# A change to a kernel

A Trainium2 kernel in Tile. Each change is traced through the code before it is run; then its result is given, and at the end why.

## The inputs

From the reference program:

~~~python
D_MODEL = 1024
BATCH = 1
SEQ = 512
DEPTH = 1
DEC_BATCH = 8
DEC_SEQ = 1
PAST_LEN = 4096
PAGE_SIZE = 128
POOL_WINDOWS = (2, 4, 8, 16)
N_POOL_GROUPS = len(POOL_WINDOWS)
POOL_GROUP_DIM = D_MODEL // 8
POOL_DIM = N_POOL_GROUPS * POOL_GROUP_DIM
POOL_STATE = max(POOL_WINDOWS) - 1
SSD_HEAD_DIM = 64
SSD_HEADS = D_MODEL // SSD_HEAD_DIM
SSD_DIM = SSD_HEADS * SSD_HEAD_DIM
SSD_GROUPS = 2
SSD_STATE = 128
SSD_CONV = 4
SSD_CHUNK = 128
CONV_DIM = SSD_DIM + 2 * SSD_GROUPS * SSD_STATE
MIX_DIM = POOL_DIM + SSD_DIM
IN_DIM = POOL_DIM + SSD_DIM + CONV_DIM + SSD_HEADS
FFN_DIM = 2816
EPS = 1e-6
kernel_name = "hymba_pool_ssd_macaron_step"
_drawn_inputs = setup_inputs
def setup_inputs(seed: int = 0) -> dict:
    key = jax.random.key(seed)
    ks = jax.random.split(key, 24)
    f32 = jnp.float32
    nrm = lambda k, shape, s: jax.random.normal(k, shape, f32) * s
    gain = lambda k, shape: 1.0 + 0.05 * jax.random.normal(k, shape, f32)
    dt0 = jnp.exp(jax.random.uniform(ks[13], (DEPTH, SSD_HEADS), f32,
                                     np.log(1e-3).astype(np.float32), np.log(1e-1).astype(np.float32)))
    return {
        "x_prompt": nrm(ks[0], (BATCH, SEQ, D_MODEL), 1.0),
        "x_sample": nrm(ks[1], (DEC_BATCH, DEC_SEQ, D_MODEL), 1.0),
        "state_pool": nrm(ks[2], (DEPTH, DEC_BATCH, POOL_STATE, POOL_DIM), 1.0),
        "state_conv": nrm(ks[3], (DEPTH, DEC_BATCH, SSD_CONV - 1, CONV_DIM), 1.0),
        "state_ssm": nrm(ks[4], (DEPTH, DEC_BATCH, SSD_HEADS, SSD_HEAD_DIM, SSD_STATE), 0.1),
        "ffn1_norm": gain(ks[5], (DEPTH, D_MODEL)),
        "ffn1_w_gate": nrm(ks[6], (DEPTH, D_MODEL, FFN_DIM), D_MODEL ** -0.5),
        "ffn1_w_up": nrm(ks[7], (DEPTH, D_MODEL, FFN_DIM), D_MODEL ** -0.5),
        "ffn1_w_down": nrm(ks[8], (DEPTH, FFN_DIM, D_MODEL), FFN_DIM ** -0.5),
        "mix_norm": gain(ks[9], (DEPTH, D_MODEL)),
        "w_in": nrm(ks[10], (DEPTH, D_MODEL, IN_DIM), D_MODEL ** -0.5),
        "w_pool": nrm(ks[11], (DEPTH, N_POOL_GROUPS, POOL_GROUP_DIM, POOL_GROUP_DIM), POOL_GROUP_DIM ** -0.5),
        "pool_scale": gain(ks[12], (DEPTH, POOL_DIM)),
        "conv_w": nrm(ks[14], (DEPTH, SSD_CONV, CONV_DIM), SSD_CONV ** -0.5),
        "conv_b": nrm(ks[15], (DEPTH, CONV_DIM), 0.01),
        "dt_bias": dt0 + jnp.log(-jnp.expm1(-dt0)),
        "a_log": jnp.log(jax.random.uniform(ks[16], (DEPTH, SSD_HEADS), f32, 1.0, 16.0)),
        "d_skip": gain(ks[17], (DEPTH, SSD_HEADS)),
        "ssd_norm": gain(ks[18], (DEPTH, SSD_DIM)),
        "w_out": nrm(ks[19], (DEPTH, MIX_DIM, D_MODEL), MIX_DIM ** -0.5),
        "ffn2_norm": gain(ks[20], (DEPTH, D_MODEL)),
        "ffn2_w_gate": nrm(ks[21], (DEPTH, D_MODEL, FFN_DIM), D_MODEL ** -0.5),
        "ffn2_w_up": nrm(ks[22], (DEPTH, D_MODEL, FFN_DIM), D_MODEL ** -0.5),
        "ffn2_w_down": nrm(ks[23], (DEPTH, FFN_DIM, D_MODEL), FFN_DIM ** -0.5),
        "final_norm": gain(jax.random.fold_in(key, 99), (D_MODEL,)),
    }
def setup_inputs(seed=0):
    import zlib
    import numpy as np
    out = dict(_drawn_inputs(seed))
    spreads = {}
    factors = {'pool_scale': 3.169, 'conv_b': 3.067, 'd_skip': 2.942, 'ffn2_norm': 3.977}
    for name, (base, spread) in spreads.items():
        noise = np.random.default_rng([zlib.crc32(name.encode()), seed]).standard_normal(out[name].shape)
        drawn = base * np.exp(spread * noise) if base else spread * noise
        out[name] = __import__('jax').numpy.asarray(drawn.astype(out[name].dtype))
    for name, factor in factors.items():
        out[name] = (out[name] * factor).astype(out[name].dtype)
    return out
~~~

## The kernel

This version passes the check below. Parts that the changes do not touch are left out, as marked.

~~~python
from contextlib import ExitStack
import numpy as np
import concourse.bass as bass
import concourse.tile as tile
from concourse import mybir
from concourse._compat import with_exitstack
F32 = mybir.dt.float32
F32R = mybir.dt.float32r
AF = mybir.ActivationFunctionType
ALU = mybir.AluOpType
PSUM = bass.MemoryType.PSUM
DRAM = bass.MemoryType.DRAM
P = 128
D = 1024
SEQ = 512
NS = 8
NT = SEQ + NS
HB = NT // 2
HALVES = (slice(0, HB), slice(HB, NT))
KD = D // P
FFN = 2816
KF = FFN // P
EPS = 1e-6
NH = 16
CH = 128
NC = SEQ // CH
WINDOWS = (2, 4, 8, 16)
PAST = 15
NX = 8
CHUNKS = (8, 8, 6)
NG = 9
ON_ACT = 4
CONV_PLAN = (
    "b0 b1 d0 b2 b3 x0 x1 v0 d1 x2 x3 d2 X0 p0 y0 c0 A0 p1 x4 m0 x5 B0 c1 p2 m1 A1 x6 c2 p3 A2 B1 x7 "
    "c3 X1 m2 A3 B2 e0"
)
GATE_PLAN = (
    "s2 A4 z0 B3 z1 s2 m3 z2 s2 B4 z3 s2 A5 G0 z4 B5 A6 z5 s2 s2 z6 s2 A7 z7 B6 s2 o0 H0 o1 B7 G1 o2 "
    "o3 g0 g1 H1 g2 g3"
)
LAST_PLAN = "h0 h2 h1 n0 h3 n1 n2 n3"
SAMPLE_U = 3 + SEQ
LU = SAMPLE_U + 4 * NS
SAMPLE_P = PAST + SEQ
LP = SAMPLE_P + 16 * NS
VEC = {}
_o = 0
for _n, _w in (("ffn1_norm", KD), ("mix_norm", KD), ("ffn2_norm", KD), ("final_norm", KD), ("pool_scale", 4),
               ("conv_w", 48), ("conv_b", 12), ("ssd_norm", NX), ("d_skip", NX), ("a_log", NX)):
    VEC[_n] = _o
    _o += _w
NVEC = _o
@with_exitstack
def tile_trunk_step(ctx: ExitStack, tc: tile.TileContext, ins: dict, outs: dict):
    nc = tc.nc
    def pool(name, side, **kw):
        return tc.alloc_tile_pool(name=name, bufs=1, side=side, reuse_waits="tile", **kw)
    cst = ctx.enter_context(tc.tile_pool(name="cst", bufs=1, side="left"))
    act = ctx.enter_context(tc.tile_pool(name="act", bufs=1, side="left"))
    wp = ctx.enter_context(tc.tile_pool(name="wp", bufs=3, side="right"))
    tmp = ctx.enter_context(tc.tile_pool(name="tmp", bufs=3, side="right"))
    dr = ctx.enter_context(tc.tile_pool(name="dr", bufs=1, space=DRAM))
    ps = [None]
    def bank(name):
        return ps[0].tile([P, 512], F32, tag="ps", name=name)
    vx = act.tile([P, NVEC + KD * NT], F32, tag="h", name="h")
    vec = vx[:, :NVEC]
    h = vx[:, NVEC:].rearrange("p (d t) -> p d t", d=KD)
    def v(name, i, n=P):
        return vec[:n, VEC[name] + i : VEC[name] + i + 1]
    ones = cst.tile([P, P], F32, tag="ones", name="ones")
    nc.vector.memset(ones, 1.0)
    eps = cst.tile([P, 1], F32, tag="eps", name="eps")
    nc.vector.memset(eps, EPS)
    def raw_pair(name):
        return wp.tile([P, 2, 1024], F32, tag="raw", bufs=2, name=f"raw_{name}")
    half = []
    def raw_tile(name):
        if not half:
            t = raw_pair(name)
            half.extend([t[:, 1], t[:, 0]])
        return half.pop()
    def split(src, n, name, hp, nb, tags):
        hi, lo = (hp.tile([P, 1024], F32R, tag=t, bufs=nb, name=f"{t}_{name}")[:, :n] for t in tags)
        h, l = hi, lo
        if len(src.shape) == 3:
            h, l = (t.rearrange("p (j c) -> p j c", j=src.shape[1]) for t in (hi, lo))
        nc.scalar.copy(h, src)
        nc.vector.tensor_tensor(out=l, in0=src, in1=h.bitcast(F32), op=ALU.subtract)
        return hi, lo
    def load_unit(src, n, name):
        raw = raw_tile(name)[:, :n]
        nc.sync.dma_start(out=raw, in_=src)
        return split(raw, n, name, wp, 3, ("whi", "wlo"))
    def mm3(ps, whi, wlo, xhi, xlo, start, stop, **kw):
        nc.tensor.matmul(ps, whi, xhi, start=start, stop=False, **kw)
        nc.tensor.matmul(ps, whi, xlo, start=False, stop=False, **kw)
        nc.tensor.matmul(ps, wlo, xhi, start=False, stop=stop, **kw)
    def ws(w, k, m=P):
        return w[:, k * m : (k + 1) * m]
    def stat(name):
        return (act.tile([P, NT], F32, tag="acc", name=f"acc_{name}"),
                act.tile([P, NT], F32, tag="r", name=f"r_{name}"))
    def new_x(xp, name):
        xh = xp.tile([P, KD, NT], F32R, tag="xa", bufs=2, name=f"xh_{name}")
        xl = xp.tile([P, KD, NT], F32R, tag="xa", bufs=2, name=f"xl_{name}")
        return xh, xl, *stat(name)
    def prep(nx, norm, d, hs, name):
        xh, xl, acc, _ = nx
        g = v(norm, d)
        nc.scalar.activation(out=xh[:, d, hs], in_=h[:, d, hs], func=AF.Copy, scale=g)
        nc.vector.scalar_tensor_tensor(out=xl[:, d, hs], in0=h[:, d, hs], scalar=g, in1=xh[:, d, hs].bitcast(F32),
                                       op0=ALU.mult, op1=ALU.subtract)
        sumsq(acc, d, hs, name)
    def sumsq(acc, d, hs, name):
        n = hs.stop - hs.start
        if d == 0:
            nc.scalar.activation(out=acc[:, hs], in_=h[:, d, hs], func=AF.Square)
        else:
            sq = tmp.tile([P, HB], F32, tag="ta", name=f"sq_{name}_{d}")
            nc.scalar.activation(out=sq[:, :n], in_=h[:, d, hs], func=AF.Square)
            nc.vector.tensor_tensor(out=acc[:, hs], in0=acc[:, hs], in1=sq[:, :n], op=ALU.add)
    def squares(nx, wx, d, name):
        if d == 0:
            nc.scalar.activation(out=nx[2], in_=h[:, d], func=AF.Square)
            return
        sq = wx.tile([P, 2, HB], F32, tag="tg", bufs=2, name=f"sq_{name}_{d}").rearrange("p b t -> p (b t)")
        nc.scalar.activation(out=sq, in_=h[:, d], func=AF.Square)
        nc.vector.tensor_tensor(out=nx[2], in0=nx[2], in1=sq, op=ALU.add)
    def rstd(r, acc, hs, width, name):
        ps = bank(f"psr_{name}")[:, : hs.stop - hs.start]
        for k, sq in enumerate(acc):
            nc.tensor.matmul(ps, ones, sq, start=k == 0, stop=k == len(acc) - 1)
        nc.scalar.activation(out=r[:, hs], in_=ps, func=AF.Sqrt, bias=eps, scale=1.0 / width)
        nc.vector.reciprocal(out=r[:, hs], in_=r[:, hs])
    def rstds(nx, name):
        for b, hs in enumerate(HALVES):
            rstd(nx[3], [nx[2][:, hs]], hs, D, f"{name}{b}")
    def new_xt(xp, name):
        return (xp.tile([P, KD // 2, 7, HB], F32R, tag="xth", name=f"xth_{name}"),
                xp.tile([P, KD // 2, 7, HB], F32R, tag="xtl", name=f"xtl_{name}"), *stat(name))
    def scaled(gp, nb, norm, j, name):
        xg = gp.tile([P, 4, HB], F32, tag="g", bufs=nb, name=f"xg_{name}{j}")
        for d, out in ((j, xg[:, 0::3]), (j + KD // 2, xg[:, 1:3])):
            nc.scalar.activation(out=out, in_=h[:, d].rearrange("p (b t) -> p b t", b=2), func=AF.Copy,
                                 scale=v(norm, d))
        return xg
    def prep_pair(nx, gp, nb, xg, j, name):
        xth, xtl, _, _ = nx
        xd = gp.tile([P, 4, HB], F32, tag="g", bufs=nb, name=f"xd_{name}{j}")
        nc.vector.tensor_tensor(out=xd[:, 0:2], in0=xg[:, 0::2], in1=xg[:, 3:4].to_broadcast([P, 2, HB]),
                                op=ALU.subtract)
        nc.vector.scalar_tensor_tensor(out=xd[:, 2], in0=xd[:, 1], scalar=-1.0, in1=xg[:, 0], op0=ALU.mult,
                                       op1=ALU.subtract)
        nc.vector.scalar_tensor_tensor(out=xd[:, 3], in0=xd[:, 2], scalar=-1.0, in1=xg[:, 1], op0=ALU.mult,
                                       op1=ALU.subtract)
        for s, t in ((xg[:, 0:3], slice(0, 3)), (xd, slice(3, 7))):
            nc.scalar.copy(xth[:, j, t], s)
            nc.vector.tensor_tensor(out=xtl[:, j, t], in0=s, in1=xth[:, j, t].bitcast(F32), op=ALU.subtract)
    class Ffn:
        def __init__(self, nx, i, wx, gp, direct):
            self.nx, self.i, self.wx, self.gp, self.direct = nx, i, wx, gp, direct
            self.w, self.A, self.BE, self.ac, self.g, self.tg, self.raw, self.banks = ({} for _ in range(8))
        def plain_load(self, f, j=None):
            if f not in self.raw:
                self.raw[f] = raw_pair(f"{self.i}_{f}")
            src = ins[f"w{self.i}gu"]
            for u in range(2):
                if j is None:
                    nc.sync.dma_start(out=self.raw[f][:, u], in_=src[2 * f + u])
                    continue
                q = (t.rearrange("p (q c) -> p q c", q=2)[:, :, j * P : j * P + P]
                     for t in (self.raw[f][:, u], src[2 * f + u]))
                nc.sync.dma_start(out=next(q), in_=next(q))
        def plain(self, f, xg, j, us=(0, 1)):
            for u in us:
                if (f, u) not in self.banks:
                    n = f"P{self.i}_{f}{u}"
                    if f == 1 and u == 0:
                        bs = [ps[0].tile([P, 512], F32, tag="A", bufs=2, name=f"{n}{b}") for b in range(2)]
                    else:
                        t = ps[0].tile([P, 2, 512], F32, tag="BE", bufs=2, name=n)
                        bs = [t[:, 0], t[:, 1]]
                    self.banks[f, u] = bs
                for q in range(2):
                    for b, slot in enumerate(((0, 1), (3, 2))):
                        nc.tensor.matmul(self.banks[f, u][b][:, :HB], ws(self.raw[f][:, u], j + 4 * q), xg[:, slot[q]],
                                         start=j == q == 0, stop=j == 3 and q == 1, skip_group_check=True)
        def plain_out(self, f):
            tg = self.wx.tile([P, 2, HB], F32, tag="tg", bufs=2, name=f"tg{self.i}_{f}")
            g = self.g[f] = self.gp.tile([P, 2, 2, HB], F32R, tag="g", bufs=NG, name=f"g{self.i}_{f}")
            for b, hs in enumerate(HALVES):
                nc.vector.tensor_tensor(out=tg[:, b], in0=self.banks[f, 0][b][:, :HB], in1=self.nx[3][:, hs], op=ALU.mult)
            nc.scalar.activation(out=tg, in_=tg, func=AF.Silu)
            for b in range(2):
                nc.vector.scalar_tensor_tensor(out=tg[:, b], in0=self.banks[f, 1][b][:, :HB], scalar=-1.0, in1=tg[:, b],
                                               op0=ALU.mult, op1=ALU.mult)
            nc.scalar.copy(g[:, 0], tg)
            nc.vector.tensor_tensor(out=g[:, 1], in0=tg, in1=g[:, 0].bitcast(F32), op=ALU.subtract)
        def load(self, f):
# ... lines 201 to 206 left out
            s1 = wx.tile([P, 2, 512], F32, tag="sw", bufs=2, name=f"s1_{n}")
            s2 = wx.tile([P, 2, 512], F32, tag="sw", bufs=2, name=f"s2_{n}")
            up0 = raw[:, 1, :512].unsqueeze(1).to_broadcast([P, 2, 512])
            diag = bass.AP(up0.tensor, up0.offset - 1024, [up0.ap[0], (1536, 2), up0.ap[2]])
            nc.vector.tensor_tensor(out=s1, in0=diag, in1=up0, op=ALU.add)
            nc.vector.tensor_tensor(out=s2[:, 0], in0=s1[:, 1], in1=raw[:, 0, :512], op=ALU.add)
# ... lines 213 to 217 left out
        def product(self, f, p):
            js = range(KD // 2)
            if f not in self.A:
                self.load(f)
                n = f"{self.i}_{f}"
                self.A[f] = ps[0].tile([P, 512], F32, tag="A", bufs=2, name=f"A{n}")
                self.BE[f] = ps[0].tile([P, 2, 512], F32, tag="BE", bufs=2, name=f"BE{n}")
                self.ac[f] = [self.wx.tile([P, 2, HB], F32, tag="ac", bufs=3, name=f"ac{n}_{q}") for q in range(2)]
            slot, dst, opens = {1: (0, 0, True), 2: (1, 1, True), 5: (3, 2, True), 6: (5, 0, False),
                                3: (2, 2, False), 7: (4, 0, False), 4: (6, 0, False)}[p]
            out = self.A[f] if dst == 0 else self.BE[f][:, dst - 1]
            (whi, wlo), k0 = self.w[f][p]
            xth, xtl = self.nx[:2]
            for j in js:
                mm3(out[:, :HB], ws(whi, k0 + j), ws(wlo, k0 + j), xth[:, j, slot], xtl[:, j, slot], opens and j == 0,
                    j == KD // 2 - 1, skip_group_check=True)
            a, c = self.ac[f]
            keep = {1: a[:, 0], 6: a[:, 1], 7: c[:, 0], 5: c[:, 1]}.get(p)
            if keep is not None:
                nc.scalar.copy(keep, out[:, :HB])
            if p == 7:
                nc.vector.tensor_tensor(out=c[:, 0], in0=c[:, 0], in1=c[:, 1], op=ALU.add)
        def gates(self, f):
            tg = self.tg[f] = self.wx.tile([P, 2, HB], F32, tag="tg", bufs=2, name=f"tg{self.i}_{f}")
            nc.vector.tensor_tensor(out=tg, in0=self.BE[f][:, :, :HB], in1=self.ac[f][0], op=ALU.add)
            nc.vector.tensor_tensor(out=tg, in0=tg, in1=self.nx[3].rearrange("p (b t) -> p b t", b=2), op=ALU.mult)
            nc.scalar.activation(out=tg, in_=tg, func=AF.Silu)
            nc.vector.tensor_tensor(out=tg[:, 1], in0=self.ac[f][1][:, 0], in1=tg[:, 1], op=ALU.mult)
        def close(self, f):
            tg = self.tg[f]
            nc.vector.tensor_tensor(out=tg[:, 0], in0=self.A[f][:, :HB], in1=tg[:, 0], op=ALU.mult)
            g = self.g[f] = self.gp.tile([P, 2, 2, HB], F32R, tag="g", bufs=NG, name=f"g{self.i}_{f}")
            nc.scalar.copy(g[:, 0], tg)
            nc.vector.tensor_tensor(out=g[:, 1], in0=tg, in1=g[:, 0].bitcast(F32), op=ALU.subtract)
        def scales(self):
            rstds(self.nx, f"f{self.i}")
            self.rn = self.wx.tile([P, NT], F32, tag="rn", bufs=1, name=f"rn{self.i}")
            nc.vector.tensor_scalar(out=self.rn, in0=self.nx[3], scalar1=-0.5, scalar2=None, op0=ALU.mult)
        def rest(self, before, last_chunk):
            lo = 0
            for c, n in enumerate(CHUNKS):
                hi = lo + n
                last = hi == KF
# ... lines 261 to 272 left out
        def step(self, f):
            if f not in self.A:
                self.product(f, 1)
            if f - 1 not in self.g and f > self.direct:
                self.product(f - 1, 4)
                self.close(f - 1)
            for p in (5, 6, 3, 7, 2):
                self.product(f, p)
            self.gates(f)
        def down(self, c, lo, hi, after):
            n = hi - lo
            banks, units = {}, {}
            def part(d, ks):
                if d not in units:
                    units[d] = load_unit(ins[f"w{self.i}d"][d, :, lo * P : hi * P], n * P, f"{self.i}d{d}_{c}")
                    banks[d] = ps[0].tile([P, 2, 512], F32, tag="BE", bufs=2, name=f"dn{self.i}_{d}_{c}")
                wh, wl = units[d]
                for b in range(2):
                    for k in ks:
                        g = self.g[lo + k]
                        mm3(banks[d][:, b, :HB], ws(wh, k), ws(wl, k), g[:, 0, b], g[:, 1, b], k == 0, k == n - 1)
            def done(d):
                t = self.wx.tile([P, 2, HB], F32, tag="tg", bufs=2, name=f"td{self.i}_{d}_{c}")
                hd = h[:, d].rearrange("p (b t) -> p b t", b=2)
                nc.vector.tensor_tensor(out=t, in0=banks[d][:, :, :HB], in1=self.rn.rearrange("p (b t) -> p b t", b=2),
                                        op=ALU.mult)
                if after is None:
                    nc.vector.tensor_tensor(out=hd, in0=t, in1=hd, op=ALU.add)
                    return
                for b, hs in enumerate(HALVES):
                    nc.vector.tensor_tensor(out=h[:, d, hs], in0=t[:, b], in1=h[:, d, hs], op=ALU.add)
                    after(d, b, hs)
# ... lines 305 to 316 left out
    def ffn_psum(name):
        ps[0] = tc.alloc_tile_pool(name=name, bufs=2, space=PSUM, reuse_waits="tile")
# ... lines 319 to 324 left out
    for j in range(KD // 2):
        for d in (j, j + KD // 2):
            q = slice(NVEC + d * NT if d else 0, NVEC + (d + 1) * NT)
            nc.sync.dma_start(out=vx[:, q], in_=ins["x"][:, q])
        ffn1.plain_load(0, j)
# ... lines 330 to 345 left out
    def before1():
        xt1.release()
        xa.append(pool("xa", "left"))
    def after1(d, b, hs):
        if not nx2:
            nx2.append(new_x(xa[0], "mx"))
        prep(nx2[0], "mix_norm", d, hs, f"mx{d}{b}")
# ... lines 353 to 357 left out
    def open_f2():
        ps[0].release()
        ffn_psum("ppf2")
        f2["wx"], f2["xt"] = pool("wx2", "right"), pool("xt2", "right")
        f2["xg"] = pool("xg2", "right")
        f2["ffn"] = Ffn(new_xt(f2["xt"], "f2"), 2, f2["wx"], None, 1)
    def fin(d, b, hs):
        nx = f2["ffn"].nx
        if b:
            squares(nx, f2["wx"], d, "f2")
        j = d - KD // 2
        if j >= 0 and b:
            f2[j] = scaled(f2["xg"], 4, "ffn2_norm", j, "f2")
    def fill(j):
        if not j:
            f2["ffn"].plain_load(0)
        f2["ffn"].plain(0, f2[j], j)
        prep_pair(f2["ffn"].nx, f2["xg"], 4, f2[j], j, "f2")
    ps[0] = tc.alloc_tile_pool(name="ppm", bufs=8, space=PSUM, reuse_waits="tile")
    mixer(tc, ins, outs, dict(locals()))
# ... lines 378 to 382 left out
    last = act.tile([P, NT], F32, tag="acc", name="acc_last")
    rl = act.tile([P, NT], F32, tag="r", name="r_last")
    res = []
    def before2():
        f2["xt"].release()
        f2["hg"] = pool("hg", "right")
        res.append(f2["hg"].tile([P, KD, NT], F32, tag="hg", name="hg"))
    def after2(d, b, hs):
        hg = res[0]
        if (d, b) == (KD - 1, 1):
            sq = tmp.tile([P, HB], F32, tag="ta", name="sq_last")
            nc.scalar.activation(out=sq, in_=h[:, d, hs], func=AF.Square)
            nc.vector.tensor_scalar(out=hg[:, d, hs], in0=h[:, d, hs], scalar1=v("final_norm", d), scalar2=None,
                                    op0=ALU.mult)
            finish(1, sq)
            return
        sumsq(last, d, hs, f"l{d}{b}")
        nc.scalar.activation(out=hg[:, d, hs], in_=h[:, d, hs], func=AF.Copy, scale=v("final_norm", d))
        if (d, b) == (KD - 1, 0):
            finish(0)
    def finish(b, sq=None):
        hs, hg = HALVES[b], res[0]
        ps = bank(f"psl{b}")
        nc.tensor.matmul(ps[:, :HB], ones, last[:, hs], start=True, stop=sq is None)
        if sq is not None:
            nc.tensor.matmul(ps[:, :HB], ones, sq, start=False, stop=True)
        nc.scalar.activation(out=rl[:, hs], in_=ps[:, :HB], func=AF.Sqrt, bias=eps, scale=1.0 / D)
        cuts = (hs.start, hs.start + HB // 2, hs.stop)
        for t in (slice(cuts[0], cuts[1]), slice(cuts[1], cuts[2])):
            n = t.stop - t.start
            tc.keep_in_program_order(nc.vector.reciprocal(out=rl[:, t], in_=rl[:, t]))
# ... lines 414 to 421 left out
def mixer(tc, ins, outs, e):
    nc = tc.nc
    cst, act, wp, tmp, dr, pool = (e[x] for x in ("cst", "act", "wp", "tmp", "dr", "pool"))
    bank, load_unit, mm3, ws, v, rstd, rstds, vec, h, nx2, raw_tile, open_f2, fin, fill = (
        e[x] for x in ("bank", "load_unit", "mm3", "ws", "v", "rstd", "rstds", "vec", "h", "nx2", "raw_tile",
                       "open_f2", "fin", "fill"))
# ... lines 428 to 430 left out
    ident = cst.tile([P, P], F32, tag="ident", name="ident")
    nc.sync.dma_start(out=ident, in_=ins["ident"])
    tri = cst.tile([P, P], F32, tag="tri", name="tri")
    nc.sync.dma_start(out=tri, in_=ins["tri"])
    sel = cst.tile([48, NH], F32, tag="sel", name="sel")
    nc.sync.dma_start(out=sel, in_=ins["sel"])
    rcnt = cst.tile([P, PAST], F32, tag="rcnt", name="rcnt")
    nc.sync.dma_start(out=rcnt, in_=ins["rcnt"])
    hv = cst.tile([P, 2, NH], F32, tag="hv", name="hv")
    nc.sync.dma_start(out=hv, in_=ins["hv"])
    spool = mp.tile([P, 4, NS, PAST], F32, tag="spool", name="spool")
    nc.sync.dma_start(out=spool, in_=ins["state_pool"])
    sconv = mp.tile([P, 12, NS, 3], F32, tag="sconv", name="sconv")
    nc.sync.dma_start(out=sconv, in_=ins["state_conv"])
    X = mp.tile([P, NX, NT], F32, tag="X", name="X")
    BC = mp.tile([P, 4, NT], F32, tag="BC", name="BC")
    npp = mp.tile([P, 4, PAST], F32, tag="npp", name="npp")
    ncp = mp.tile([P, 12, 3], F32, tag="ncp", name="ncp")
    def inproj(src, name):
        wh, wl = load_unit(src, D, f"in{name}")
        bs = [bank(f"in{name}{b}") for b in range(2)]
        for b, hs in enumerate(HALVES):
            for k in range(KD):
                mm3(bs[b][:, :HB], ws(wh, k), ws(wl, k), xh[:, k, hs], xl[:, k, hs], k == 0, k == KD - 1)
        return bs
    def evac(bs, buf, off, soff, sstep):
        nb = SEQ - HB
        nc.vector.tensor_tensor(out=buf[:, off : off + HB], in0=bs[0][:, :HB], in1=r[:, :HB], op=ALU.mult)
        nc.vector.tensor_tensor(out=buf[:, off + HB : off + SEQ], in0=bs[1][:, :nb], in1=r[:, HB:SEQ], op=ALU.mult)
        nc.vector.tensor_tensor(out=buf[:, soff : soff + sstep * (NS - 1) + 1 : sstep], in0=bs[1][:, nb:HB],
                                in1=r[:, SEQ:NT], op=ALU.mult)
    wdt = raw_tile("dt")[:, : KD * NH].rearrange("p (k h) -> p k h", k=KD)
    nc.sync.dma_start(out=wdt, in_=ins["w_dt"])
    w48 = wp.tile([P, 1024], F32R, tag="whi", name="w48")[:, : KD * 48].rearrange("p (k h) -> p k h", k=KD)
    nc.gpsimd.memset(w48.bitcast(F32), 0.0)
    nc.scalar.copy(w48[:, :, :NH], wdt)
    nc.vector.tensor_tensor(out=w48[:, :, 32:48], in0=wdt, in1=w48[:, :, :NH].bitcast(F32), op=ALU.subtract)
    dtb = [bank(f"dt{b}") for b in range(2)]
    for b, hs in enumerate(HALVES):
        for k in range(KD):
            if k:
                nc.tensor.matmul(dtb[b][:NH, :HB], w48[:, k, :NH], xl[:, k, hs], start=False, stop=False)
            nc.tensor.matmul(dtb[b][:48, :HB], w48[:, k], xh[:, k, hs], start=k == 0, stop=k == KD - 1)
            if not k:
                nc.tensor.matmul(dtb[b][:NH, :HB], w48[:, k, :NH], xl[:, k, hs], start=False, stop=False)
    rstds(nx2[0], "mx")
    dv = mp.tile([48, NT], F32, tag="h0", bufs=2, name="dv")
    for b, hs in enumerate(HALVES):
        nc.vector.tensor_tensor(out=dv[:, hs], in0=dtb[b][:48, :HB], in1=r[:48, hs], op=ALU.mult)
    tok = mp.tile([P, 2, NC + 1, NH], F32, tag="tok", name="tok")
    scr_dt = dr.tile([NH, NS], F32, name="scr_dt")
    scr_acs = dr.tile([NC * NH, CH], F32, name="scr_acs")
    shp = [P, NC + 1, NH]
    def token_dt():
        ps = bank("psdv")
        for c in range(NC + 1):
            n = min(CH, NT - c * CH)
            nc.tensor.matmul(ps[:n, c * NH : (c + 1) * NH], dv[:, c * CH : c * CH + n], sel, start=True, stop=True)
        v_, e_, s_, q_ = (mp.tile(shp, F32, tag=f"dt{n}", name=f"dt_{n}") for n in "vesq")
        dt = tok[:, 0]
        nc.vector.memset(v_[:, NC], 0.0)
        nc.vector.tensor_tensor(out=v_[:, :NC], in0=ps[:, : NC * NH].rearrange("p (c h) -> p c h", c=NC),
                                in1=hv[:, 0:1].to_broadcast([P, NC, NH]), op=ALU.add)
        nc.vector.tensor_tensor(out=v_[:NS, NC], in0=ps[:NS, NC * NH : (NC + 1) * NH], in1=hv[:NS, 0], op=ALU.add)
        nc.scalar.activation(out=e_, in_=v_, func=AF.Abs)
        nc.scalar.activation(out=e_, in_=e_, func=AF.Exp, scale=-1.0)
        am = cst.tile([P, NH], F32, tag="am", name="am")
        tc.keep_in_program_order(nc.scalar.activation(out=am, in_=hv[:, 1], func=AF.Exp))
        nc.vector.tensor_scalar(out=s_, in0=e_, scalar1=2.0, scalar2=None, op0=ALU.add)
        nc.vector.reciprocal(out=s_, in_=s_)
        nc.vector.tensor_tensor(out=s_, in0=s_, in1=e_, op=ALU.mult)
        nc.vector.tensor_tensor(out=q_, in0=s_, in1=s_, op=ALU.mult)
# ... lines 503 to 507 left out
        dta = mp.tile([P, NC, NH], F32, tag="dta", name="dta")
        nc.vector.tensor_tensor(out=dta, in0=dt[:, :NC], in1=am.unsqueeze(1).to_broadcast([P, NC, NH]), op=ALU.mult)
        return dta
    def token_acs(dta):
        ps = bank("psacs")
        nc.tensor.matmul(ps[:, : NC * NH], tri, dta.rearrange("p c h -> p (c h)"), start=True, stop=True)
        nc.tensor.transpose(ps[:NH, 128 : 128 + NS], tok[:NS, 0, NC], ident[:NS, :NS])
        nc.scalar.activation(out=tok[:, 1, :NC], in_=ps[:, : NC * NH].rearrange("p (c h) -> p c h", c=NC),
                             func=AF.Copy, scale=-1.0)
        dts = mp.tile([NH, NS], F32, tag="dts", name="dts")
        nc.scalar.copy(dts, ps[:NH, 128 : 128 + NS])
        nc.sync.dma_start(out=scr_dt, in_=dts)
    def head_acs():
        ps = bank("psah")
        nc.tensor.transpose(ps[: NC * NH, :CH], tok[:, 1, :NC].rearrange("p c h -> p (c h)"), ident)
        ach = mp.tile([NC * NH, CH], F32, tag="ach", name="ach")
        nc.scalar.copy(ach, ps[: NC * NH, :CH])
        nc.sync.dma_start(out=scr_acs, in_=ach)
    def conv(i, bs, dst):
        U = cv[0].tile([P, LP], F32, tag="cu", bufs=6, name=f"U{i}")
        A = cv[0].tile([P, LP], F32, tag="cu", bufs=6, name=f"A{i}")
# ... lines 529 to 533 left out
        def w(j):
            return v("conv_w", 4 * i + j)
        nc.scalar.activation(out=A[:, :n], in_=U[:, 0:n], func=AF.Identity, scale=w(0), bias=v("conv_b", i))
        for j in range(1, 4):
            nc.vector.scalar_tensor_tensor(out=A[:, :n], in0=U[:, j : j + n], scalar=w(j), in1=A[:, :n],
# ... lines 539 to 544 left out
    catp = mp.tile([P, 2, 4, NT], F32R, tag="catp", name="catp")
    wph = mp.tile([P, NT], F32R, tag="wph", name="wph")[:, :512]
    wpo = mp.tile([P, 512], F32R, tag="wpo", name="wpo")
    def pool_weights():
        wpl = raw_tile("wpl")[:, :512]
        nc.sync.dma_start(out=wpl, in_=ins["w_pool"])
        nc.scalar.copy(wph, wpl)
        nc.vector.tensor_tensor(out=wpo, in0=wpl, in1=wph.bitcast(F32), op=ALU.subtract)
    def pooling(g):
        w = WINDOWS[g]
        bs = inproj(ins["w_in"][12 + g], f"p{g}")
        U = cv[0].tile([P, LP], F32, tag="cu", bufs=6, name=f"PU{g}")
# ... lines 557 to 561 left out
        while step < w:
            nxt = cv[0].tile([P, LP], F32, tag="cu", bufs=6, name=f"PW{g}_{step}")
            lo = 2 * step - 1
            nc.gpsimd.tensor_tensor(out=nxt[:, lo:LP], in0=cur[:, lo:LP], in1=cur[:, lo - step : LP - step], op=ALU.add)
            cur, step = nxt, 2 * step
        first = slice(PAST, PAST + w - 1)
        sx = slice(SAMPLE_P + PAST, LP, 16)
        nc.gpsimd.tensor_tensor(out=cur[:, first], in0=cur[:, first], in1=rcnt[:, : w - 1], op=ALU.mult)
        held["pool"] = nc.gpsimd.tensor_tensor(out=cur[:, first], in0=cur[:, first], in1=U[:, first], op=ALU.subtract)
        nc.gpsimd.tensor_copy(npp[:, g], U[:, SEQ : SEQ + PAST])
        nc.gpsimd.tensor_copy(spool[:, g], us[:, :, 1:16])
        def centre():
            for q in (slice(PAST + w - 1, PAST + SEQ), sx):
                nc.vector.scalar_tensor_tensor(out=cur[:, q], in0=cur[:, q], scalar=1.0 / w, in1=U[:, q],
                                               op0=ALU.mult, op1=ALU.subtract)
            for q, t in ((slice(PAST, PAST + SEQ), slice(0, SEQ)), (sx, slice(SEQ, NT))):
                nc.scalar.copy(catp[:, 0, g, t], cur[:, q])
                nc.vector.tensor_tensor(out=catp[:, 1, g, t], in0=cur[:, q], in1=catp[:, 0, g, t].bitcast(F32),
                                        op=ALU.subtract)
        def mix():
            for b, hs in enumerate(HALVES):
                ps = bank(f"pm{g}{b}")
                mm3(ps[:, :HB], ws(wph, g), ws(wpo, g), catp[:, 0, g, hs], catp[:, 1, g, hs], True, True)
                sc = v("pool_scale", g)
                nc.scalar.activation(out=catp[:, 0, g, hs], in_=ps[:, :HB], func=AF.Copy, scale=sc)
                nc.vector.scalar_tensor_tensor(out=catp[:, 1, g, hs], in0=ps[:, :HB], scalar=sc,
                                               in1=catp[:, 0, g, hs].bitcast(F32), op0=ALU.mult, op1=ALU.subtract)
        return centre, mix
    sdt = mp.tile([P, NX, NS], F32, tag="sdt", name="sdt")
    sdec = mp.tile([P, NX, NS], F32, tag="sdec", name="sdec")
    sxdt = mp.tile([P, NX, NS], F32, tag="sxdt", name="sxdt")
    ysm = mp.tile([P, NX, NS], F32, tag="ysm", name="ysm")
    scr_bc = dr.tile([NS, 512], F32, name="scr_bc")
    def sample_decay():
        for j in range(2):
            nc.sync.dma_start(
                out=sdt[64 * j : 64 * j + 64],
                in_=scr_dt.rearrange("(q j) t -> j q t", j=2)[j].unsqueeze(0).to_broadcast([64, NX, NS]))
        aexp = cst.tile([P, NX], F32, tag="aexp", name="aexp")
        tc.keep_in_program_order(nc.scalar.activation(out=aexp, in_=vec[:, VEC["a_log"] : VEC["a_log"] + NX], func=AF.Exp))
        nc.vector.tensor_tensor(out=sdec, in0=sdt, in1=aexp.unsqueeze(2).to_broadcast([P, NX, NS]), op=ALU.mult)
        nc.scalar.activation(out=sdec, in_=sdec, func=AF.Exp, scale=-1.0)
    def sample_bc():
        bcs = bank("bcs")
        for j in range(4):
            nc.tensor.transpose(bcs[:NS, j * P : (j + 1) * P], BC[:, j, SEQ:NT], ident)
        bct = mp.tile([NS, 512], F32, tag="ho", bufs=2, name="bct")
        nc.scalar.copy(bct, bcs[:NS, :])
        nc.sync.dma_start(out=scr_bc, in_=bct)
    def sample_x(g):
        gs = slice(4 * g, 4 * g + 4)
        nc.vector.tensor_tensor(out=sxdt[:, gs], in0=sdt[:, gs], in1=X[:, gs, SEQ:NT], op=ALU.mult)
    def sample(b, g):
        gs = slice(4 * g, 4 * g + 4)
        shp = [P, 4, P]
        bcb = mp.tile([P, 2, P], F32, tag="bcb", bufs=2, name=f"bcb{b}{g}")
        nc.sync.dma_start(out=bcb, in_=scr_bc.rearrange("b (a g n) -> b g a n", a=2, g=2)[b, g].unsqueeze(0)
                          .to_broadcast([P, 2, P]))
        h0 = mp.tile(shp, F32, tag="h0", bufs=2, name=f"h0_{b}{g}")
        nc.sync.dma_start(out=h0, in_=ins["state_ssm"][:, b, gs])
        o = mp.tile(shp, F32, tag="ho", bufs=2, name=f"ho_{b}{g}")
        for q in range(4):
            j = 4 * g + q
            nc.scalar.activation(out=o[:, q], in_=bcb[:, 0], func=AF.Copy, scale=sxdt[:, j, b : b + 1])
            nc.vector.scalar_tensor_tensor(out=h0[:, q], in0=h0[:, q], scalar=sdec[:, j, b : b + 1], in1=o[:, q],
                                           op0=ALU.mult, op1=ALU.add)
# ... lines 628 to 631 left out
    hst = mp.tile([P, 2, 512], F32, tag="hst", name="hst")
    pair = {}
    def ssd_a(c, g):
        cs = slice(c * CH, (c + 1) * CH)
        pb = bank(f"pb{c}{g}")
        nc.tensor.transpose(pb[:, :P], BC[:, g, cs], ident)
        nc.tensor.matmul(pb[:, P : 2 * P], BC[:, g, cs], BC[:, 2 + g, cs], start=True, stop=True)
        bt = mp.tile([P, P], F32, tag="bt", bufs=3, name=f"bt{c}{g}")
        nc.scalar.copy(bt, pb[:, :P])
        scm = mp.tile([P, P], F32, tag="scm", bufs=3, name=f"scm{c}{g}")
        nc.vector.tensor_tensor(out=scm, in0=pb[:, P : 2 * P], in1=tri, op=ALU.mult)
        px = bank(f"px{c}{g}")
        for q in range(4):
            nc.tensor.transpose(px[:, q * P : (q + 1) * P], X[:, 4 * g + q, cs], ident)
        ab = mp.tile([P, 8, P], F32, tag="ab", bufs=3, name=f"ab{c}{g}")
        nc.sync.dma_start(out=ab, in_=scr_acs[c * NH + 8 * g : c * NH + 8 * g + 8].unsqueeze(0).to_broadcast([P, 8, P]))
        dtc = tok[:, 0, c, 8 * g : 8 * g + 8]
        atc = tok[:, 1, c, 8 * g : 8 * g + 8]
        we = mp.tile([P, 8], F32, tag="we", bufs=2, name=f"we{c}{g}")
        nc.gpsimd.tensor_tensor(out=we, in0=ab[:, :, CH - 1], in1=atc, op=ALU.subtract)
        nc.scalar.activation(out=we, in_=we, func=AF.Exp)
        E = cd = None
        if c > 0:
            E = mp.tile([P, 4, P], F32, tag="E", bufs=2, name=f"E{c}{g}")
            for j in range(2):
                nc.scalar.activation(out=E[64 * j : 64 * j + 64], in_=ab[64 * j : 64 * j + 64, j::2, :], func=AF.Exp)
            cd = mp.tile([P, 8], F32, tag="cd", bufs=2, name=f"cd{c}{g}")
            nc.scalar.activation(out=cd, in_=ab[:, :, CH - 1], func=AF.Exp)
        G = ab
        for q in range(ON_ACT):
            nc.scalar.activation(out=G[:, q], in_=ab[:, q], func=AF.Relu, scale=-1.0, bias=atc[:, q : q + 1])
        for q in range(ON_ACT, 8):
            nc.vector.tensor_scalar(out=G[:, q], in0=ab[:, q], scalar1=atc[:, q : q + 1], scalar2=0.0,
                                    op0=ALU.subtract, op1=ALU.min)
        nc.scalar.activation(out=G[:, :ON_ACT], in_=G[:, :ON_ACT], func=AF.Exp, scale=-1.0)
        held["exp"] = nc.scalar.activation(out=G[:, ON_ACT:], in_=G[:, ON_ACT:], func=AF.Exp)
        xdt = mp.tile([P, 8, 64], F32, tag="xdt", bufs=2, name=f"xdt{c}{g}")
        nc.vector.tensor_tensor(out=xdt, in0=px.rearrange("p (a b) -> p a b", a=8),
                                in1=dtc.unsqueeze(2).to_broadcast([P, 8, 64]), op=ALU.mult)
        xw = mp.tile([P, 8, 64], F32, tag="xw", bufs=2, name=f"xw{c}{g}")
        nc.gpsimd.tensor_tensor(out=xw, in0=xdt, in1=we.unsqueeze(2).to_broadcast([P, 8, 64]), op=ALU.mult)
        nc.vector.tensor_tensor(out=G, in0=G, in1=scm.unsqueeze(1).to_broadcast([P, 8, P]), op=ALU.mult)
        pair[c, g] = bt, xdt, xw, G, E, cd
    def ssd_b(c, g):
        cs = slice(c * CH, (c + 1) * CH)
        bt, xdt, xw, G, E, cd = pair[c, g]
        if c > 0:
            yo = bank(f"yo{c}{g}")
            for q in range(4):
                nc.tensor.matmul(yo[:, q * P : (q + 1) * P], hst[:, g, q * P : (q + 1) * P], BC[:, 2 + g, cs],
                                 start=True, stop=True)
        pst = bank(f"pst{c}{g}")
        nc.tensor.matmul(pst, bt, xw.rearrange("p a b -> p (a b)"), start=True, stop=True)
        yd = bank(f"yd{c}{g}")
        for q in range(8):
            nc.tensor.matmul(yd[64 * (q % 2) : 64 * (q % 2) + 64, (q // 2) * P : (q // 2 + 1) * P], xdt[:, q],
                             G[:, q], start=True, stop=True)
        if c == 0:
            nc.scalar.copy(hst[:, g], pst)
        else:
            hv8 = hst[:, g].rearrange("p (a b) -> p a b", a=8)
            nc.gpsimd.tensor_tensor(out=hv8, in0=hv8, in1=cd.unsqueeze(2).to_broadcast([P, 8, 64]), op=ALU.mult)
            nc.vector.tensor_tensor(out=hst[:, g], in0=pst, in1=hst[:, g], op=ALU.add)
        yr = yd.rearrange("p (q l) -> p q l", q=4)
# ... lines 696 to 698 left out
            yr = E
        for q in range(4):
            nc.vector.scalar_tensor_tensor(out=X[:, 4 * g + q, cs], in0=X[:, 4 * g + q, cs],
                                           scalar=v("d_skip", 4 * g + q), in1=yr[:, q], op0=ALU.mult, op1=ALU.add)
    zbox = []
    def zproj(j):
        if not zbox:
            zbox.append(cv[0].tile([P, NX, NT], F32, tag="zs", name="zs"))
        bs = inproj(ins["w_in"][16 + j], f"z{j}")
        for b, hs in enumerate(HALVES):
            nc.vector.tensor_tensor(out=zbox[0][:, j, hs], in0=bs[b][:, :HB], in1=r[:, hs], op=ALU.mult)
    def wout(cat, j, d2, fin=None):
        wh, wl = load_unit(ins["w_out"][j, d2], 1024, f"wo{j}{d2}")
        for d in (2 * d2, 2 * d2 + 1):
            for b, hs in enumerate(HALVES):
                ps = bank(f"wo{j}_{d}{b}")
                for k in range(4):
                    i = (d % 2) * 4 + k
                    mm3(ps[:, :HB], ws(wh, i), ws(wl, i), cat[:, 0, k, hs], cat[:, 1, k, hs], k == 0, k == 3)
                nc.vector.tensor_tensor(out=h[:, d, hs], in0=ps[:, :HB], in1=h[:, d, hs], op=ALU.add)
                if fin is not None:
                    fin(d, b, hs)
    cats = {}
    def gate(g):
        zs = zbox[0]
        gs = slice(4 * g, 4 * g + 4)
        with tc.issue_after(held["exp"].ins):
            nc.scalar.activation(out=zs[:, gs], in_=zs[:, gs], func=AF.Silu)
        for q in range(4):
            i = 4 * g + q
            nc.vector.scalar_tensor_tensor(out=X[:, i, SEQ:NT], in0=X[:, i, SEQ:NT], scalar=v("d_skip", i),
                                           in1=ysm[:, i], op0=ALU.mult, op1=ALU.add)
            nc.vector.tensor_tensor(out=zs[:, i], in0=X[:, i], in1=zs[:, i], op=ALU.mult)
    def gate_out(g):
        zs = zbox[0]
        ry = mp.tile([P, NT], F32, tag="wph", name=f"yr{g}")
        acc = act.tile([P, NT], F32, tag="acc", name=f"yacc{g}")
        for b, hs in enumerate(HALVES):
            sq = [acc[:, hs]] + [tmp.tile([P, HB], F32, tag="ta", name=f"ysq{g}{q}{b}") for q in range(1, 4)]
            for q in range(4):
                nc.scalar.activation(out=sq[q], in_=zs[:, 4 * g + q, hs], func=AF.Square)
            rstd(ry, sq, hs, 512, f"y{g}{b}")
        cat = cats[g] = xa.tile([P, 2, 4, NT], F32R, tag="xa", bufs=2, name=f"catg{g}")
        for q in range(4):
            i = 4 * g + q
            gn = v("ssd_norm", i)
            nc.vector.tensor_tensor(out=zs[:, i], in0=zs[:, i], in1=ry, op=ALU.mult)
            nc.scalar.activation(out=cat[:, 0, q], in_=zs[:, i], func=AF.Copy, scale=gn)
            nc.vector.scalar_tensor_tensor(out=cat[:, 1, q], in0=zs[:, i], scalar=gn, in1=cat[:, 0, q].bitcast(F32),
                                           op0=ALU.mult, op1=ALU.subtract)
    smp = [(b, g) for g in range(2) for b in range(NS)]
    def samples(n):
        for _ in range(n):
            if smp:
                with tc.issue_after(held["pool"].ins):
                    sample(*smp.pop(0))
    pooled, box = [], {}
    def ssd(c):
        return c % NC, c // NC
    def outs_a():
        nc.sync.dma_start(out=outs["ncp"], in_=ncp)
        nc.sync.dma_start(out=outs["ncs"], in_=sconv)
        nc.sync.dma_start(out=outs["npp"], in_=npp)
        nc.sync.dma_start(out=outs["nps"], in_=spool)
    stages = {
        "b": lambda j: conv(8 + j, inproj(ins["w_in"][j], f"bc{j}"), BC[:, j]),
        "x": lambda j: conv(j, inproj(ins["w_in"][4 + j], f"x{j}"), X[:, j]),
        "d": lambda j: box.update(dta=token_dt()) if j == 0 else (token_acs(box["dta"]), sample_decay()) if j == 1 else head_acs(),
        "v": lambda j: pool_weights(),
        "y": lambda j: sample_bc(),
        "X": sample_x,
        "p": lambda j: pooled.append(pooling(j)),
        "c": lambda j: pooled[j][0](),
        "m": lambda j: pooled[j][1](),
        "s": samples,
        "A": lambda j: ssd_a(*ssd(j)),
        "B": lambda j: ssd_b(*ssd(j)),
        "z": zproj,
# ... lines 777 to 784 left out
    def run(plan):
        for t in plan.split():
            stages[t[0]](int(t[1:]))
# ... lines 788 to 797 left out
def _feat(a):
    n = a.shape[-1] // P
    return np.moveaxis(a.reshape(*a.shape[:-1], n, P), (-1, -2), (0, 1))
def _units(w):
    k, m = w.shape
    return np.ascontiguousarray(w.reshape(k // P, P, m // P, P).transpose(2, 1, 0, 3).reshape(m // P, P, k))
def _layout(i):
# ... lines 805 to 836 left out
    a["sel"] = np.concatenate([np.eye(NH), np.zeros((NH, NH)), np.eye(NH)]).astype(np.float32)
    a["tri"] = np.triu(np.ones((P, P), np.float32))
    a["rcnt"] = c(np.broadcast_to((1.0 / np.arange(1, PAST + 1)).astype(np.float32), (P, PAST)))
    return a
_OUTS = {"y": (P, KD, NT), "npp": (P, 4, PAST), "ncp": (P, 12, 3), "nsp": (P, D), "nps": (P, 4, NS, PAST),
         "ncs": (P, 12, NS, 3), "nss": (P, NS, NX, P)}
def kernel(**inputs):
# ... lines 844 to 847 left out
    ins = {n[3:]: nc.dram_tensor(n, a.shape, mybir.dt.from_np(a.dtype), kind="ExternalInput").ap()
           for n, a in arrays.items()}
    outs = {n: nc.dram_tensor(f"out_{n}", s, F32, kind="ExternalOutput").ap() for n, s in _OUTS.items()}
    with tile.TileContext(nc, schedule_with_timeline_sim=True) as tc:
        tile_trunk_step(tc, ins, outs)
    res = _run(nc, [arrays], core_ids=[0]).results[0]
    o = {n: np.asarray(res[f"out_{n}"]) for n in _OUTS}
    def rows(t):
        t = np.moveaxis(t, (1, 0), (-2, -1))
        return np.ascontiguousarray(t.reshape(*t.shape[:-2], -1))
# ... lines 858 to 869 left out
~~~

## The check

Each version is built for the chip and then run in the instruction-level simulator with its race detector on. The run must end, and the outputs must be finite and agree with the reference within bounds. A version can fail by a data race, a semaphore race, a deadlock, NaN or inf, wrong values, a read of memory that it has not written, or a refusal by the build. The simulator fills memory that was never written with NaN and refuses most reads of bytes that still belong to an earlier tile. Tile gives a tile its slot at its first write; tiles of one tag take their slots in the order in which the code first writes them, while other ready work may be reordered; a deadlock over slots is found when the kernel is built. The race detector takes semaphore waits and drains, with what follows from them, as order. Queue order serves between TensorE's matmuls and transposes, except in the row-tile case below; on another engine it does not order a compute instruction's write after an earlier compute instruction's read, whatever the distance. It also counts as data races, when nothing orders them, two engines on one PSUM bank and 32-partition quadrant, reads included; two matmuls from different row tiles of one tiling mode into one bank and quadrant; and two Pool instructions in which different Q7 cores both read or both write the same 16 partitions, the cores being counted from each operand's start partition. A wait on an engine's compute instruction covers its earlier compute instructions. Most reads of SBUF or PSUM bytes last written under another tensor's name are refused, padding included.

## Change 1, to the kernel above

~~~diff
--- before.py
+++ after.py
@@ -16,6 +16,7 @@
 NS = 8
 NT = SEQ + NS
 HB = NT // 2
+QB = NT // 4
 HALVES = (slice(0, HB), slice(HB, NT))
 KD = D // P
 FFN = 2816
@@ -127,15 +128,23 @@
         sq = wx.tile([P, 2, HB], F32, tag="tg", bufs=2, name=f"sq_{name}_{d}").rearrange("p b t -> p (b t)")
         nc.scalar.activation(out=sq, in_=h[:, d], func=AF.Square)
         nc.vector.tensor_tensor(out=nx[2], in0=nx[2], in1=sq, op=ALU.add)
-    def rstd(r, acc, hs, width, name):
-        ps = bank(f"psr_{name}")[:, : hs.stop - hs.start]
-        for k, sq in enumerate(acc):
-            nc.tensor.matmul(ps, ones, sq, start=k == 0, stop=k == len(acc) - 1)
-        nc.scalar.activation(out=r[:, hs], in_=ps, func=AF.Sqrt, bias=eps, scale=1.0 / width)
-        nc.vector.reciprocal(out=r[:, hs], in_=r[:, hs])
+    def rstd(r, acc, width, name):
+        sums = bank(f"psr_{name}")
+        for q in range(4):
+            for k, sq in enumerate(acc):
+                nc.tensor.matmul(sums[32 * q : 32 * q + 32, :QB], ones[:, :32], sq[:, q * QB : q * QB + QB],
+                                 start=k == 0, stop=k == len(acc) - 1)
+        rq = tmp.tile([P, HB], F32, tag="ta", name=f"rq_{name}")[:, :QB]
+        nc.scalar.activation(out=rq, in_=sums[:, :QB], func=AF.Sqrt, bias=eps, scale=1.0 / width)
+        nc.vector.reciprocal(out=rq, in_=rq)
+        for b, hs in enumerate(HALVES):
+            wide = bank(f"psw_{name}{b}")
+            for q in (2 * b, 2 * b + 1):
+                row = slice(32 * q, 32 * q + 1)
+                nc.tensor.matmul(wide[:, q % 2 * QB : q % 2 * QB + QB], ones[row], rq[row], start=True, stop=True)
+            nc.scalar.copy(r[:, hs], wide[:, :HB])
     def rstds(nx, name):
-        for b, hs in enumerate(HALVES):
-            rstd(nx[3], [nx[2][:, hs]], hs, D, f"{name}{b}")
+        rstd(nx[3], [nx[2]], D, name)
     def new_xt(xp, name):
         return (xp.tile([P, KD // 2, 7, HB], F32R, tag="xth", name=f"xth_{name}"),
                 xp.tile([P, KD // 2, 7, HB], F32R, tag="xtl", name=f"xtl_{name}"), *stat(name))
@@ -732,12 +741,10 @@
     def gate_out(g):
         zs = zbox[0]
         ry = mp.tile([P, NT], F32, tag="wph", name=f"yr{g}")
-        acc = act.tile([P, NT], F32, tag="acc", name=f"yacc{g}")
-        for b, hs in enumerate(HALVES):
-            sq = [acc[:, hs]] + [tmp.tile([P, HB], F32, tag="ta", name=f"ysq{g}{q}{b}") for q in range(1, 4)]
-            for q in range(4):
-                nc.scalar.activation(out=sq[q], in_=zs[:, 4 * g + q, hs], func=AF.Square)
-            rstd(ry, sq, hs, 512, f"y{g}{b}")
+        sq = [X[:, 4 * g + q] for q in range(4)]
+        for q in range(4):
+            nc.scalar.activation(out=sq[q], in_=zs[:, 4 * g + q], func=AF.Square)
+        rstd(ry, sq, 512, f"y{g}")
         cat = cats[g] = xa.tile([P, 2, 4, NT], F32R, tag="xa", bufs=2, name=f"catg{g}")
         for q in range(4):
             i = 4 * g + q
~~~

### Trace

1. Hunks in the diff's order.
- Hunk 1 adds `QB = NT // 4` = 130; HB = 260 = 2·QB.
- Hunk 2 rewrites `rstd`. One PSUM tile `sums` (tag "ps") takes four column blocks in four quadrants. A new SBUF tile `rq` (pool tmp, tag "ta") takes Sqrt and reciprocal. Two more "ps" tiles `wide` take one-row broadcast matmuls from `ones[row]` and `rq[row]`, and a ScalarE copy fills `r[:, hs]`. `rstds` calls it once instead of per half.
- Hunk 3, `gate_out`, drops the `acc` tile and the three "ta" tiles per half, writes the squares into `X[:, 4g+q]`, and calls `rstd` once.

2. The sum matmuls. `matmul(sums[32q:32q+32, :QB], ones[:, :32], sq[:, q*QB:q*QB+QB])` has K = 128, M = 32, N = 130.
- q=0: partitions 0-31, tokens 0-129. q=1: 32-63, tokens 130-259. q=2: 64-95, tokens 260-389. q=3: 96-127, tokens 390-519.
- The four blocks cover all NT = 520 tokens, and 130 fp32 is 520 bytes, inside one 2 KiB bank.
- Both operands start at SBUF partition 0, so all four share row tile 0 and differ only in column tile. The Trainium skill, "PSUM — Partial Sum Buffer", allows different column tiles into one bank on disjoint partitions.

3. Do the four `start=True` matmuls disturb each other's accumulation? In `gate_out` len(acc) = 4, and the k loop is inside the q loop, so group q opens at k=0 and closes at k=3 before q+1 opens. Each opening clears bits only in its own quadrant. For `rstds` len(acc) = 1, and every matmul is start and stop together. The sums are right.

4. The tile `rq`. `activation(out=rq, in_=sums[:, :QB], Sqrt, bias=eps)` reads 128 partitions × 130 columns, all written in step 2. `eps` is [P,1] and matches. ScalarE reads the bank after TensorE's writes through a data dependency on the same tile. The reciprocal is in place on VectorE and waits for the Sqrt. After it, every partition of quadrant q holds the scale of tokens q·130 to q·130+129. Columns 130-259 of the "ta" slot are neither written nor read.

5. The broadcast matmuls, by hand. `matmul(wide[:, q%2*QB : q%2*QB+QB], ones[row], rq[row], start=True, stop=True)` has K = 1, M = 128, N = 130.
- b=0, tile `psw_{name}0`: q=0 uses row partition 0, columns 0-129; q=1 uses row partition 32, columns 130-259.
- b=1, tile `psw_{name}1`: q=2 uses partition 64, columns 0-129; q=3 uses partition 96, columns 130-259.
- `ones` is fully set by its memset, and `rq` rows 0, 32, 64, 96 are written in step 4.
- The second `start=True` clears written-bits but not data, and nothing accumulates, so the values in `wide[:, :HB]` would equal the scale of `HALVES[b]` in token order.

6. Which array tiles do these matmuls use? The Trainium skill, "TensorE: Matmul & The Clock Gate", takes the row of the tile position from the partition where `lhsT` and `rhs` start, at 0/32/64/96, and says matmuls in distinct row groups run concurrently. Starts 0, 32, 64, 96 are therefore legal positions. They make q=0 and q=1 row tiles 0 and 1 of the same shape (K = 1, M = 128), hence of one tiling mode. Both write `wide[:, ...]` over partitions 0-127, so all four quadrants of the same bank.

7. Does anything order q=1 after q=0?
- The two are adjacent in the inner loop `for q in (2 * b, 2 * b + 1)`, with no instruction between them in the code.
- q=0 waits on VectorE's reciprocal of `rq` and on the release of the bank's earlier tile. q=1 needs the same things and nothing that q=0 produces.
- Their outputs are disjoint columns, 0-129 and 130-259, and their inputs are only read.
- `nc.scalar.copy(r[:, hs], wide[:, :HB])` waits for both, but comes after both.
- Tile gives these two TensorE instructions on one bank of one tile queue order only, and the check does not accept queue order across row tiles of one tiling mode in one bank and quadrant.
- The check counts two matmuls from different row tiles of one tiling mode into one bank and quadrant as a data race. Disjoint columns do not help, because the PSUM page of the Trainium skill says different row tiles cannot access one bank at the same time and software must synchronise them.
No semaphore wait or drain lies between the pair, so it is a data race. The pair q=2, q=3 on `psw_{name}1` has the same form with row tiles 2 and 3.

8. When is it met? `scales` calls `rstds(self.nx, f"f{self.i}")` for the first FFN, whose call site is left out. The printed `rstds(nx2[0], "mx")` in `mixer` reaches the pair in any case, as do both `gate_out` calls.

9. Can the build stop earlier on PSUM slots? Each `rstd` takes three "ps" tiles.
- In the FFN pools `bufs=2`. The banks are "A" 2×1, "BE" 2×2 and "ps" 2×1, 8 in all, unchanged. `sums` takes slot one and `psw0` slot two. `psw1` waits for `sums`, whose last reader is the Sqrt, which depends only on step 2's matmuls. No cycle forms.
- In "ppm" `bufs=8`. At `rstds(nx2[0], "mx")` the two `dtb` banks are held until `dv` is written, which needs `r`. That is 2 + 3 = 5 of 8 slots.

10. SBUF slots. `rq` has the shape [P, HB] of the other "ta" tiles with `bufs=3`, and is released after the broadcast matmuls read it. `gate_out` now holds one "ta" tile in place of three, and one "acc" tile per call is gone. Space does not grow. The waits that go with `yacc` only ordered the reuse of the "acc" slot, and the next "acc" tile still waits for the release of the one before it.

11. Is `X` free to overwrite in `gate_out(g)`? `gate(g)` last reads it in `tensor_tensor(out=zs[:, i], in0=X[:, i], in1=zs[:, i])`. The Square reads `zs[:, 4g+q]`, which that instruction writes, so the overwrite follows the read by a cross-engine wait. Earlier readers of group g are `ssd_a`, `ssd_b` and `sample_x`. In GATE_PLAN, B3 precedes G0 and H0, and B7 precedes G1 and H1; X0 and X1 are in CONV_PLAN. The stage letters G and H are bound in lines left out. The bytes stay under the name `X`, all 520 columns are written, and the dtype is F32 like `ones`.

12. Weighing. Shapes, indices, accumulation flags, slots and the reuse of `X` hold on the printed lines. The one fault is step 7: adjacent matmuls from row tiles 0 and 1, then 2 and 3, write one bank with queue order alone. It is present on every schedule. A refusal by the build of the one-partition operands is not shown by any printed line. The forecast is a data race on the `wide` bank at the first `rstd`.

Verdict before the run: it fails with a data race (chance of passing: 7 in 100).

### Result

The version failed with a data race.

~~~text
PsumBankConflict: PSUM bank conflict (core 0): PE WRITE(psw_f10_218) and the earlier PE WRITE(psw_f10_218) both use PSUM bank 5, partitions 0-31, and nothing orders them: the earlier instruction is PE instruction #27 and engine PE is only synchronized with PE instructions through #19. PSUM collision: two Tensor Engine matmuls from different row tiles (stationary operands at SBUF partitions 0 and 32, tiling mode 32x128) write the same PSUM bank quadrant (partitions 0-127 and 0-127) without ordering. The PE array runs different row tiles of one tiling mode concurrently; on trn2 this is NRT error 1004 (PSUM_COLLISION) at 4 or more fp32 columns per matmul and silently wrong sums at 1-2 columns.
Prior Instruction I-219 :  PE Matmult wait:S[DVE_49]>=21 out=[dt.float32@psw_f10_218_set:[[512, 128], [1, 130]]] in=[dt.float32@rq_f1_215_set:[[260, 1], [1, 130]], dt.float32@ones_70_set:[[128, 1], [1, 128]]] start_tensor_calc=True stop_tensor_calc=True tile_size=(32, 128) tile_position=(0, 0) 
Current Instruction I-220 :  PE Matmult out=[dt.float32@psw_f10_218_set+130:[[512, 128], [1, 130]]] in=[dt.float32@rq_f1_215_set+8320:[[260, 1], [1, 130]], dt.float32@ones_70_set+4096:[[128, 1], [1, 128]]] start_tensor_calc=True stop_tensor_calc=True tile_size=(32, 128) tile_position=(32, 0)  update:S[PE_49]+=9
~~~

## Trying a fix

Step 7 found this: I-219 and I-220 are q=0 and q=1 of the first `rstds`, at `ones[row]` partitions 0 and 32, both writing `psw_f10_218` in bank 5. Each row tile needs its own PSUM tile; a copy after each matmul keeps the slots turning.

~~~diff
--- before.py
+++ after.py
@@ -138,10 +138,9 @@
         nc.scalar.activation(out=rq, in_=sums[:, :QB], func=AF.Sqrt, bias=eps, scale=1.0 / width)
         nc.vector.reciprocal(out=rq, in_=rq)
-        for b, hs in enumerate(HALVES):
-            wide = bank(f"psw_{name}{b}")
-            for q in (2 * b, 2 * b + 1):
-                row = slice(32 * q, 32 * q + 1)
-                nc.tensor.matmul(wide[:, q % 2 * QB : q % 2 * QB + QB], ones[row], rq[row], start=True, stop=True)
-            nc.scalar.copy(r[:, hs], wide[:, :HB])
+        for q in range(4):
+            wide = bank(f"psw_{name}{q}")
+            row = slice(32 * q, 32 * q + 1)
+            nc.tensor.matmul(wide[:, :QB], ones[row], rq[row], start=True, stop=True)
+            nc.scalar.copy(r[:, q * QB : q * QB + QB], wide[:, :QB])
     def rstds(nx, name):
         rstd(nx[3], [nx[2]], D, name)
~~~

Live tiles never share a bank, and a reused slot waits for the ScalarE copy that followed its earlier matmul, so no two row tiles meet unordered. Each `rstd` now takes five "ps" tiles; with two slots the last three wait only for the Sqrt or a copy of the same `rstd`, and in `ppm` two `dtb` banks plus five make seven of eight. The four copies cover 520 columns. A fault hidden behind the first race, in the reuse of `X` or left-out stages, is the remaining risk. Chance of passing: 88 in 100.

The patched version passed the check.

The pass confirms five "ps" tiles per `rstd` without a slot deadlock, and the new use of `X`; the patched version was not run on a chip. The patch cures the fault: live row tiles write separate banks, and a reused bank waits for its reader. It gives up the shared bank per half, for two more PSUM tiles and two more copies per `rstd`. No other printed place needs mending.

## Why change 1 failed

The deciding rule stands in the message and in the Trainium skill, "PSUM — Partial Sum Buffer": different row tiles of one tiling mode must not write one bank and quadrant together, and software must order them. Before the change, `matmul(ps, ones, sq, ...)` read all 128 partitions from partition 0, so every sum had one row tile and queue order served.

A chip would be harmed too: that page gives error 1004 from 4 fp32 columns, and these matmuls write 130 (not run on a chip).

The trace in hindsight. Steps 6 and 7 hold. Step 8 rested on the left-out call of `scales`; the name `psw_f10` confirms that the first FFN meets the pair. Step 11 rested on the left-out binding of the G and H stages; the patched version keeps the squares in `X` and passes. The first run also settles that the build accepts one-partition operands and finds no slot deadlock with step 9's three tiles. The message names only the first pair; the patched version separates the pair q=2, q=3 as well.

To carry over. When a change adds matmuls whose operands start at different SBUF partitions among 0, 32, 64 and 96 with the same tile shape, check whether two of them write the same PSUM bank and quadrant with only queue order between them. Disjoint columns do not make that safe.
